# A change to a kernel

A Trainium2 kernel in Tile for eight cores. Each change is traced through the code before it is run; then its result is given, and at the end why.

## The inputs

From the reference program:

~~~python
D_MODEL = 1024
BATCH = 1
SEQ = 256
DEPTH = 1
D_MIX = D_MODEL
ATTN_HEADS = 8
HEAD_DIM = 64
D_ATTN = ATTN_HEADS * HEAD_DIM
CONV_GROUPS = 8
D_CONV = D_MIX - D_ATTN
CONV_WIDTH = 3
IDX_HEADS = 8
IDX_DIM = 64
MAX_TOPK = 256
Q_BLOCK = 128
PEER_HEADS = 8
PEER_KEYS = 128
PEER_EXPERTS = PEER_KEYS * PEER_KEYS
PEER_HALF = 128
PEER_QDIM = 2 * PEER_HALF
PEER_TOPK = 16
EPS = 1e-6
SPLITS = [D_ATTN, D_ATTN, D_ATTN, D_CONV, D_CONV, D_CONV, IDX_HEADS * IDX_DIM, IDX_DIM, IDX_HEADS]
D_IN = sum(SPLITS)
kernel_name = "hybrid_dsa_shortconv_peer_block"
_drawn_inputs = setup_float32
def setup_float32(seed: int = 0) -> dict:
    key = jax.random.key(0)
    ks = jax.random.split(key, 20)
    f32 = jnp.float32
    nrm = lambda k, shape, s: jax.random.normal(k, shape, f32) * s
    return {
        "x": nrm(ks[0], (BATCH, SEQ, D_MODEL), 1.0),
        "c": nrm(ks[1], (BATCH, D_MODEL), 1.0),
        "norm1_w": 1.0 + nrm(ks[2], (D_MODEL,), 0.02),
        "norm2_w": 1.0 + nrm(ks[3], (D_MODEL,), 0.02),
        "w_ada": nrm(ks[4], (D_MODEL, 6 * D_MODEL), D_MODEL ** -0.5),
        "b_ada": nrm(ks[5], (6 * D_MODEL,), 0.02),
        "w_in": nrm(ks[6], (D_MODEL, D_IN), D_MODEL ** -0.5),
        "q_norm_w": 1.0 + nrm(ks[7], (HEAD_DIM,), 0.02),
        "k_norm_w": 1.0 + nrm(ks[8], (HEAD_DIM,), 0.02),
        "conv_w": nrm(ks[9], (CONV_WIDTH, D_CONV), CONV_WIDTH ** -0.5),
        "conv_b": nrm(ks[10], (D_CONV,), 0.01),
        "attn_out_norm_w": 1.0 + nrm(ks[11], (D_ATTN,), 0.02),
        "conv_out_norm_w": 1.0 + nrm(ks[12], (D_CONV,), 0.02),
        "w_out": nrm(ks[13], (D_MIX, D_MODEL), D_MIX ** -0.5),
        "peer_wq": nrm(ks[14], (D_MODEL, PEER_HEADS * PEER_QDIM), D_MODEL ** -0.5),
        "peer_subkeys": nrm(ks[15], (PEER_HEADS, 2, PEER_KEYS, PEER_HALF), PEER_HALF ** -0.5),
        "peer_u": nrm(ks[16], (PEER_EXPERTS, D_MODEL), D_MODEL ** -0.5),
        "peer_v": nrm(ks[17], (PEER_EXPERTS, D_MODEL), PEER_HEADS ** -0.5),
    }
def setup_float32(seed=0):
    import zlib
    import numpy as np
    out = dict(_drawn_inputs(seed))
    spreads = {}
    factors = {'norm2_w': 10.736,
     'q_norm_w': 8.0,
     'k_norm_w': 8.0,
     'conv_b': 8.0,
     'attn_out_norm_w': 12.183,
     'conv_out_norm_w': 13.36}
    for name, (base, spread) in spreads.items():
        noise = np.random.default_rng([zlib.crc32(name.encode()), seed]).standard_normal(out[name].shape)
        drawn = base * np.exp(spread * noise) if base else spread * noise
        out[name] = __import__('jax').numpy.asarray(drawn.astype(out[name].dtype))
    for name, factor in factors.items():
        out[name] = (out[name] * factor).astype(out[name].dtype)
    return out
def setup_inputs():
    return {k: jnp.asarray(v).astype(jnp.bfloat16) for k, v in setup_float32(0).items()}
~~~

## The kernel

This version passes the check below. Parts that the changes do not touch are left out, as marked.

~~~python
import numpy as np
import concourse.bass as bass
from concourse import mybir
ALL = ("core_a", "core_b", "hbm")
BF = mybir.dt.bfloat16
F32 = mybir.dt.float32
OP = mybir.AluOpType
AF = mybir.ActivationFunctionType
AX = mybir.AxisListType
ET = mybir.EngineType
GROUPS = [list(range(8))]
EPS = 1e-6
NEG = -1e30
def input_shard_spec():
    return {
        "c": (None, ALL),
        "w_ada": (ALL, None),
        "conv_w": (None, ALL),
        "conv_b": (ALL,),
        "peer_subkeys": (ALL, None, None, None),
        "peer_u": (ALL, None),
        "peer_v": (ALL, None),
    }
def kernel(tc, ins, outs):
    with tc.manual_schedule(engines={ET.PE, ET.Activation, ET.DVE, ET.SP}):
        body(tc, ins, outs)
def body(tc, ins, outs):
    nc = tc.nc
    V, S, P, PE, SY = nc.vector, nc.scalar, nc.gpsimd, nc.tensor, nc.sync
    def bc(ap, axis, n):
        a = ap.unsqueeze(axis)
        shp = list(a.shape)
        shp[axis] = n
        return a.to_broadcast(shp)
    def gate(inst, dep):
        tc.add_manual_dep(
            inst.ins,
            dep.ins.name,
            mybir.DependencyInfo(mybir.DependencyClass.Sync, mybir.DependencyReason.DATA),
            reason="pace the loads",
        )
    def dperm(ap, k):
        return ap.rearrange("p (m k) -> p k m", k=8)[:, k]
    def exchange(stream, outs_, moves, shared_ins=()):
        with tc.collective(
            replica_groups=GROUPS, shared_outs=outs_, shared_ins=list(shared_ins), sems=1, stream=stream
        ) as cc:
            (recv,) = cc.sems
            total = 0
            start = len(nc.cur_bb.bb.instructions)
            for o, i, kw in moves:
                total += cc.remote_dma_broadcast_einops(o, i, remote_sem=recv, **kw)
            triggers = [i for i in nc.cur_bb.bb.instructions[start:] if isinstance(i, mybir.InstRemoteDMABroadcastHostgenTriggerAnt)]
            extra = dict(acquire_for_writing=list(shared_ins)) if shared_ins else {}
            cc.wait_inc(recv, total, acquire=outs_, **extra)
        return triggers[-1]
    with (
        tc.sbuf_pool(name="sb", bufs=1) as sb,
        tc.sbuf_pool(name="ur", bufs=4) as urp,
        tc.psum_pool(name="psm", bufs=4) as psm,
        tc.psum_pool(name="pst", bufs=2) as pst,
        tc.psum_pool(name="psv", bufs=2) as psv,
    ):
        pools = [sb]
        def t(shape, dt, name, tag=None):
            kw = {"tag": tag} if tag else {}
            return pools[-1].tile(shape, dt, name=name, **kw)
        early = tc.sbuf_pool(name="early", bufs=1)
        ep = early.__enter__()
        def te(shape, dt, name):
            return ep.tile(shape, dt, name=name)
        def mm_ps(name):
            return psm.tile([128, 512], F32, name=name, tag="mm")
        def ac_ps(name):
            return psv.tile([128, 512], F32, name=name, tag="acc")
        def tp_ps(name):
            return pst.tile([128, 1024], BF, name=name, tag="tp")
        c_sb = t([128, 1], BF, "c_sb")
        SY.dma_start(out=c_sb[:], in_=ins["c"][0, :].rearrange("(p o) -> p o", o=1))
        x_sb = te([128, 2, 1024], BF, "x_sb")
        for n in range(2):
            SY.dma_start(out=x_sb[:, n, :], in_=ins["x"][0][128 * n : 128 * n + 128, :])
        wada = te([128, 6144], BF, "wada")
        SY.dma_start(out=wada[:, 0:2048], in_=ins["w_ada"][:, 0:2048])
        vec = t([56, 128], BF, "vec")
        SY.dma_start(out=vec[0:48, :], in_=ins["b_ada"][:].rearrange("(k p) -> k p", p=128))
        SY.dma_start(out=vec[48:56, :], in_=ins["norm1_w"][:].rearrange("(k p) -> k p", p=128))
        pid = SY.partition_id()
        win = ins["w_in"]
        wt = te([128, 8, 520], BF, "wt")
        IQ, IK, Q, K, CC, CB, CX, VV, IW = 0, 64, 128, 192, 256, 320, 384, 448, 512
        def dyn_cols(dst, base, n):
            return SY.dma_start(
                out=wt[:, :, dst : dst + n],
                in_=win[:, bass.ds(pid * n + base, n)].rearrange("(k p) c -> p k c", p=128),
            )
        dyn_cols(IQ, 3072, 64)
        causal = np.where(np.arange(256)[None, :] <= np.arange(256)[:, None], 0.0, NEG).astype(np.float32)
        table = np.full((8, 64, 128), NEG, np.float32)
        for r in range(8):
            table[r, 0:16] = causal[16 * r : 16 * r + 16, 0:128]
            table[r, 16:32] = causal[128 + 16 * r : 144 + 16 * r, 0:128]
            table[r, 48:64] = causal[128 + 16 * r : 144 + 16 * r, 128:256]
        causal_d = nc.inline_tensor(table.reshape(512, 128), name="causal_tab")
        cneg = t([64, 128], F32, "cneg")
        SY.dma_start(out=cneg[:], in_=causal_d[bass.ds(pid * 64, 64), :])
        SY.dma_start(out=wt[:, :, IK : IK + 64], in_=win[:, 3584:3648].rearrange("(k p) c -> p k c", p=128))
        dyn_cols(IW, 3648, 1)
        d_q = dyn_cols(Q, 0, 64)
        dyn_cols(K, 512, 64)
        dyn_cols(VV, 1024, 64)
        dyn_cols(CC, 2048, 64)
        dyn_cols(CX, 2560, 64)
        dyn_cols(CB, 1536, 64)
        wq = t([128, 8, 256], BF, "wq")
        sk = t([128, 2, 128], BF, "sk")
        SY.dma_start(out=sk[:], in_=ins["peer_subkeys"][0].rearrange("h n m -> n h m"))
        SY.dma_start(out=wada[:, 2048:3584], in_=ins["w_ada"][:, 2048:3584])
        d_wq = SY.dma_start(out=wq[:], in_=ins["peer_wq"][:, bass.ds(pid * 256, 256)].rearrange("(k p) c -> p k c", p=128))
        ve2 = t([21, 128], BF, "ve2")
        V.memset(ve2[:], 0.0)
        x_own = t([32, 1024], BF, "x_own")
        for q in range(2):
            SY.dma_start(out=x_own[16 * q : 16 * q + 16, :], in_=ins["x"][0][bass.ds(pid * 16 + 128 * q, 16), :])
        wo = sb.tile([128, 8, 1024], BF, name="wo", tag="wo")
        SY.dma_start(out=wada[:, 3584:6144], in_=ins["w_ada"][:, 3584:6144])
        SY.dma_start(out=wo[:, 4:6, :], in_=ins["w_out"][512:768, :].rearrange("(k p) d -> p k d", p=128))
        d_wo = SY.dma_start(out=wo[:, 6:8, :], in_=ins["w_out"][768:1024, :].rearrange("(k p) d -> p k d", p=128))
        for g in range(2):
            SY.dma_start(
                out=wo[:, 2 * g : 2 * g + 2, :],
                in_=ins["w_out"][256 * g : 256 * g + 256, :].rearrange("(k p) d -> p k d", p=128),
            )
        v_sb = t([128, 16, 1024], BF, "v_sb")
        u_sb = [urp.tile([128, 4, 1024], BF, name=f"u_sb{g}", tag="u") for g in range(4)]
        SY.dma_start(
            out=u_sb[0][:, 0:2], in_=ins["peer_u"][0:256, :].rearrange("(i j) d -> j i d", j=128)
        )
        def load_u(b0, n):
            return [
                SY.dma_start(
                    out=u_sb[b0 // 4][32 * q : 32 * q + 32, b0 % 4 : b0 % 4 + n].rearrange("e i (b d) -> e (i b) d", b=4),
                    in_=ins["peer_u"][128 * b0 : 128 * (b0 + n), 256 * q : 256 * q + 256].rearrange("(b e) d -> e b d", e=32),
                )
                for q in range(4)
            ][0]
        d_u = {b0: load_u(b0, n) for b0, n in ((2, 2), (4, 2), (6, 1), (7, 1), (8, 2), (10, 2), (12, 2), (14, 2))}
        d_v = [
            SY.dma_start(
                out=v_sb[:, 4 * g : 4 * g + 4, :],
                in_=ins["peer_v"][512 * g : 512 * g + 512, :].rearrange("(i j) d -> j i d", j=128),
            )
            for g in range(4)
        ]
        h2 = t([128, 8, 8, 32], BF, "h2")
        xr = t([128, 8, 32], F32, "xr")
        ltrt = t([128, 2, 16, 128], BF, "ltrt")
        lt, rt = ltrt[:, 0], ltrt[:, 1]
        S.preload_act_table_set("natural_log_exp_and_others")
        idf = t([128, 128], F32, "idf")
        P.memset(idf[:], 0.0)
        P.affine_select(
            out=idf[:], in_=idf[:], compare_op=OP.not_equal, fill=1.0, base=0, pattern=[[-1, 128]], channel_multiplier=1
        )
        qa = t([128, 1280], BF, "qa")
        qb = t([64, 1280], BF, "qb")
        V.memset(qa[:], 0.0)
        V.memset(qb[:], 0.0)
        mneg = t([64, 128], BF, "mneg")
        zer = te([128, 256], BF, "zer")
        V.memset(zer[:], 0.0)
        eps_t = t([128, 1], F32, "eps_t")
        V.memset(eps_t[:], EPS)
        onesb = t([128, 128], BF, "onesb")
        V.memset(onesb[:], 1.0 / 512)
        blk64 = t([128, 128], F32, "blk64")
        V.memset(blk64[:], 0.0)
        V.memset(blk64[0:64, 0:64], 1.0 / 64)
        V.memset(blk64[64:128, 64:128], 1.0 / 64)
        up = te([64, 258], BF, "up")
        V.memset(up[:, 0:2], 0.0)
        cnb = t([64, 128], BF, "cnb")
        sel = te([128, 320], F32, "sel")
        P.memset(sel[:], 0.0)
        mask16 = t([128, 16], F32, "mask16")
        def rsqrt(out, in_, scale):
            S.activation(out, in_, AF.Ln, bias=eps_t[0 : out.shape[0]], scale=scale)
            S.activation(out, out, AF.Exp, scale=-0.5)
        def warm(n):
            ps = ac_ps(f"warm{len(warmed)}")
            warmed.append(0)
            for _ in range(n):
                PE.matmul(ps[:, 0:256], lhsT=zer[:, 0:128], rhs=zer[:], start=True, stop=True)
        warmed = []
        V.tensor_reduce(out=mask16[:], in_=idf[:].rearrange("p (h t) -> p t h", t=16), axis=AX.X, op=OP.add)
        idb = t([128, 128], BF, "idb")
        V.tensor_copy(idb[:], idf[:])
        eighth = te([16, 32], BF, "eighth")
        V.memset(eighth[:], 0.0)
        V.tensor_scalar_mul(eighth[:].rearrange("p (b two) -> p b two", two=2)[:, :, 0], idf[0:16, 0:16], 0.125)
        th = t([128, 1], F32, "th")
        silu = t([128, 1], F32, "silu")
        shl = t([128, 2], BF, "shl")
        V.tensor_scalar(out=th[:], in0=c_sb[:], scalar1=-1.0, scalar2=80.0, op0=OP.mult, op1=OP.min)
        S.activation(th[:], th[:], AF.Exp)
        V.tensor_scalar_add(th[:], th[:], 1.0)
        V.reciprocal(th[:], th[:])
        V.tensor_mul(silu[:], th[:], c_sb[:])
        V.tensor_copy(shl[:, 0:1], silu[:])
        V.tensor_sub(shl[:, 1:2], silu[:], shl[:, 0:1])
        def mod_mm(b0, n, name):
            ps = ac_ps("modps" + name)
            if b0 == 0:
                PE.matmul(ps[:, 0:32], lhsT=vec[0:16, :], rhs=eighth[:], start=True, stop=False, skip_group_check=True)
            for b in range(n):
                PE.matmul(
                    ps[:, 2 * b : 2 * b + 2], lhsT=wada[:, (b0 + b) * 128 : (b0 + b + 1) * 128], rhs=shl[:], start=(b0 > 0), stop=True, skip_group_check=(b0 == 0)
                )
            return ps
        def mod_send(ps, n, name, stream):
            part = t([128, n], F32, "modp" + name)
            last = V.tensor_reduce(
                out=part[:], in_=ps[:, 0 : 2 * n].rearrange("p (b two) -> p b two", two=2), axis=AX.X, op=OP.add
            )
            allp = t([128, 8, n], F32, "moda" + name)
            mod_triggers.append(exchange(stream, [allp[:]], [(allp[:], part[:], dict(repeat="R p f -> S p R f"))]))
            return allp, last
        def mod_sum(allp, b0, n, name):
            res = t([128, n], F32, "mod" + name)
            V.tensor_reduce(out=res[:], in_=allp[:].rearrange("p r b -> p b r"), axis=AX.X, op=OP.add)
            if b0:
                V.tensor_add(res[:], res[:], vT[:, b0 : b0 + n])
            return res
# ... lines 234 to 238 left out
        dg = te([128, 2, 2, 128], BF, "dg")
        vps = tp_ps("vps")
        PE.transpose(vps[:, 0:56], vec[:], idb[0:56, 0:56])
        vT = t([128, 56], F32, "vT")
        m1ps = mod_mm(0, 16, "1")
        def diag_hi(n):
            S.activation(dg[:, n, 0, :], idf[:], AF.Identity, scale=rr[:, n : n + 1])
        def diag_lo(n):
            V.scalar_tensor_tensor(
                out=dg[:, n, 1, :], in0=idf[:], scalar=rr[:, n : n + 1], in1=dg[:, n, 0, :], op0=OP.mult, op1=OP.subtract
            )
# ... lines 250 to 259 left out
        diag_lo(1)
        gate(d_q, m1last)
        with tc.issue_after(mod_triggers[0]):
            P.tensor_copy(cnb[:], cneg[:])
        P.dma_start(out=ve2[0:8, :], in_=ins["norm2_w"][:].rearrange("(k p) -> k p", p=128))
        P.dma_start(out=ve2[8:12, :], in_=ins["attn_out_norm_w"][:].rearrange("(k p) -> k p", p=128))
        P.dma_start(out=ve2[12:16, :], in_=ins["conv_out_norm_w"][:].rearrange("(k p) -> k p", p=128))
        P.dma_start(out=ve2[16:19, 0:64], in_=ins["conv_w"][:, :])
        P.dma_start(out=ve2[19:20, 0:64], in_=ins["conv_b"][:].rearrange("(o p) -> o p", o=1))
        P.dma_start(out=ve2[20:21, 0:64], in_=ins["q_norm_w"][:].rearrange("(o p) -> o p", o=1))
        P.dma_start(out=ve2[20:21, 64:128], in_=ins["k_norm_w"][:].rearrange("(o p) -> o p", o=1))
        V.tensor_copy(vT[:], vps[:, 0:56])
        xps = [mm_ps(f"xps{b}") for b in range(4)]
# ... lines 273 to 287 left out
        iwp = pst.tile([128, 512], F32, name="iwp", tag="tp")
# ... lines 289 to 300 left out
        def dummy(n):
            for _ in range(n):
                PE.matmul(wps_[:, 0:256], lhsT=zer[:, 0:128], rhs=zer[:], start=True, stop=True)
        def h_low(k):
            i_ = PE.matmul(p1[:, 0:256], lhsT=wt[:, k, IQ : IQ + 128], rhs=hl[:, k, :], start=False, stop=(k == 7))
            dummy(1)
            return i_
        order = (0, 2, 4, 6, 1, 3, 5, 7)
        for j, k in enumerate(order):
            xk = xps[k // 2][:, 256 * (k % 2) : 256 * (k % 2) + 256]
            S.activation(hh[:, k, 0:256], xk, AF.Identity, scale=a1[:, k : k + 1])
            V.scalar_tensor_tensor(
                out=hl[:, k, :], in0=xk, scalar=a1[:, k : k + 1], in1=hh[:, k, 0:256], op0=OP.mult, op1=OP.subtract
# ... lines 314 to 333 left out
        hlx = te([128, 2, 2, 128], BF, "hlx")
        hi, lo = hlx[:, :, 0], hlx[:, :, 1]
        p1v = p1[:, 0:256].rearrange("p (q t) -> p q t", q=2)
        iqx = t([128, 2, 2, 8, 16], BF, "iqx")
        iwx = t([128, 2], F32, "iwx")
        def bias_of(ps, m, name):
            b_ = t([m, 1], F32, name)
            V.tensor_reduce(out=b_[:], in_=ps[0:m, 256:258], axis=AX.X, op=OP.add)
            return b_
        S.activation(hi, p1v, AF.Identity, bias=b1[:])
        lo_ = V.scalar_tensor_tensor(out=lo, in0=p1v, scalar=b1[:], in1=hi, op0=OP.add, op1=OP.subtract)
        gate(d_wq, lo_)
        iw = t([128, 3], F32, "iw")
        V.tensor_copy(iw[:], iwp[:, 0:3])
        V.tensor_scalar_add(iw[:, 0:2], iw[:, 0:2], iw[:, 2:3])
        def qv(tile_):
            return tile_.rearrange("p (q s t) -> p q s t", q=2, s=8)
        a2a = dict(rearrange="R p q S t -> S p R q t")
        exchange(
            "iq",
            [iqx[64:128]],
            [
                (iqx[64:128, q], hlx[0:64, q].rearrange("p e (s t) -> p e s t", s=8), dict(rearrange="R p e S t -> S p e R t"))
                for q in (1, 0)
            ],
        )
        exchange("iw", [iwx[:]], [(iwx[:], iw[:, 0:2], dict(rearrange="R (S p) n -> S (R p) n"))])
        def proj_pass(ps, col, m, src, start, stop, ks=range(8)):
            w = 258 if src is hh else 256
            return [
                PE.matmul(
                    ps[0:m, 0:w], lhsT=wt[:, k, col : col + m], rhs=src[:, k, :], start=(start and k == 0), stop=(stop and k == 7)
                )
                for k in ks
            ]
        v2ps = tp_ps("v2ps")
        PE.transpose(v2ps[:, 0:21], ve2[:], idb[0:21, 0:21])
        p2 = mm_ps("p2")
        proj_pass(p2, Q, 128, hh, True, False)
        proj_pass(p2, Q, 128, hl, False, True)
        scps = mm_ps("scps")
        PE.matmul(scps[0:64, 0:128], lhsT=idb[0:64, 0:64], rhs=cnb[:], start=True, stop=False)
        rl = te([128, 384], F32, "rl")
        scp = {}
        for n in (1, 0):
            w = 128 * (n + 1)
            scp[n] = mm_ps(f"scp{n}")
            for i, (a, b) in enumerate(((0, 0), (0, 1), (1, 0))):
                PE.matmul(
                    scp[n][:, 0:w].rearrange("p (q t) -> p q t", t=128),
                    lhsT=iqx[64:128, n, a].rearrange("p r t -> p (r t)"),
                    rhs=hlx[64:128, 0 : n + 1, b],
                    start=(i == 0),
                    stop=(i == 2),
                )
        V.tensor_scalar_mul(
            sel[:, 80:272].rearrange("p (a x) -> p a x", x=96)[:, :, 0:16], bc(mask16[:], 1, 2), iwx[:, 1:2]
        )
        V.tensor_scalar_mul(sel[:, 0:16], mask16[:], iwx[:, 0:1])
        vB = t([128, 21], F32, "vB")
        V.tensor_copy(vB[:], v2ps[:, 0:21])
        V.tensor_scalar_mul(vB[0:64, 20:21], vB[0:64, 20:21], 0.125)
        dw = te([64, 3, 64], BF, "dw")
        for j in range(3):
            V.tensor_scalar_mul(dw[:, j, :], idf[0:64, 0:64], vB[0:64, 16 + j : 17 + j])
        b2 = bias_of(p2, 128, "b2")
        sqq = te([128, 256], F32, "sqq")
        qkb = te([128, 256], F32, "qkb")
        S.activation(sqq[:], p2[:, 0:256], AF.Square, bias=b2[:])
        V.tensor_scalar(out=rl[:, 128:384], in0=scp[1][:, 0:256], scalar1=0.0, scalar2=None, op0=OP.max)
        S.activation(rl[:, 0:128], scp[0][:, 0:128], AF.Relu)
        S.activation(qkb[:], p2[:, 0:256], AF.Identity, bias=b2[:])
        msq = pst.tile([128, 512], F32, name="msq", tag="tp")
        PE.matmul(msq[:, 0:256], lhsT=blk64[:], rhs=sqq[:], start=True, stop=True)
        for j, i in enumerate((1, 2, 0)):
            PE.matmul(
                scps[0:64, 0:128],
                lhsT=sel[:, 64 * i : 64 * i + 64],
                rhs=rl[:, 128 * i : 128 * i + 128],
                start=False,
                stop=(j == 2),
            )
        p3 = ac_ps("p3")
        proj_pass(p3, CC, 128, hh, True, True)
        rep = t([64, 2, 4, 32], BF, "rep")
        P.memset(rep[:], 0.0)
        p4 = ac_ps("p4")
        proj_pass(p4, CX, 64, hh, True, True)
        skT = t([128, 2, 128], BF, "skT")
        wqT = [sb.tile([128, 1024], BF, name=f"wqT{h}", tag=f"lr{h}") for h in range(2)]
        skp = tp_ps("skp")
        for h in range(2):
            PE.transpose(skp[:, 128 * h : 128 * h + 128], sk[:, h, :], idb[:])
        vp = mm_ps("vp")
        for n in range(2):
            for e in range(2):
                for k in range(8):
                    PE.matmul(
                        vp[:, 64 * n : 64 * n + 64],
                        lhsT=hh[:, k, 128 * n : 128 * n + 128] if e == 0 else hh[:, k, 256:257].to_broadcast([128, 128]),
                        rhs=wt[:, k, VV : VV + 64],
                        start=(e == 0 and k == 0),
                        stop=(e == 1 and k == 7),
                    )
        xo = t([128, 8, 32], F32, "xo")
        rn = te([128, 256], F32, "rn")
        qkn = te([128, 256], F32, "qkn")
        qkh = te([128, 256], BF, "qkh")
        qkl = te([128, 256], BF, "qkl")
        v_own = te([128, 2, 64], BF, "v_own")
        cc_sb = te([64, 256], F32, "cc_sb")
        cb_sb = te([64, 256], F32, "cb_sb")
        rsqrt(rn[:], msq[:, 0:256], 1.0)
        kall = t([128, 8, 256], BF, "kall", tag="kall")
        vall = t([128, 8, 128], BF, "vall")
        ycv = t([128, 9, 32], F32, "ycv")
        gath = dict(repeat="R p f -> S p R f")
        def qd(ap):
            return ap.rearrange("p r (q t) -> p r q t", q=2)
        def spread(ap):
            return ap.rearrange("p (r x) -> p r x", x=160)[:, :, 0:32].rearrange("p r (q t) -> p r q t", q=2)
        qk_trigger = []
        def send_qk():
            qk_trigger.append(exchange(
                "qk",
                [kall[:], qa[:], qb[:]],
                [
                    (spread(qa[0:64]), qv(qkh[0:64, :]), a2a),
                    (spread(qa[64:128]), qv(qkh[0:64, :]), a2a),
                    (kall[0:64], qkh[64:128, :], gath),
                    (spread(qb[:]), qv(qkl[0:64, :]), a2a),
                    (kall[64:128], qkl[64:128, :], gath),
                ],
            ))
        cps = mm_ps("cps")
        yc = te([64, 256], F32, "yc")
        cy_sb = te([64, 256], F32, "cy_sb")
        bs = {}
        cx_sb = te([64, 256], F32, "cx_sb")
        def step_b3():
            bs[3] = bias_of(p3, 128, "b3")
            S.activation(cc_sb[:], p3[0:64, 0:256], AF.Identity, bias=bs[3][0:64])
        def step_qkn():
            V.scalar_tensor_tensor(out=qkn[:], in0=qkb[:], scalar=vB[:, 20:21], in1=rn[:], op0=OP.mult, op1=OP.mult)
            S.copy(qkh[:], qkn[:])
        def step_b4():
            b4 = bias_of(p4, 64, "b4")
            S.activation(cx_sb[:], p4[0:64, 0:256], AF.Identity, bias=b4[:])
            P.tensor_mul(up[:, 2:258], cx_sb[:], cc_sb[:])
            S.copy(skT[:], skp[:, 0:256].rearrange("p (h n) -> p h n", h=2))
            S.activation(cb_sb[:], p3[64:128, 0:256], AF.Identity, bias=bs[3][64:128])
            S.copy(v_own[:].rearrange("p n c -> p (n c)"), vp[:, 0:128])
        def step_qkl():
            V.tensor_sub(qkl[:], qkn[:], qkh[:])
            send_qk()
        def step_up():
            for j in range(3):
                PE.matmul(cps[0:64, 0:256], lhsT=dw[:, j, :], rhs=up[:, j : j + 256], start=(j == 0), stop=(j == 2))
            S.copy(wqT[0][:], wqps[0][:])
            S.activation(cy_sb[:], cps[0:64, 0:256], AF.Identity, bias=vB[0:64, 19:20])
            wq_transposes(1)
            S.copy(wqT[1][:], wqps[1][:])
        vc_trigger = []
        def step_yc():
            yc_last = P.tensor_mul(yc[:], cy_sb[:], cb_sb[:])
            vc_trigger.append(exchange(
                "vc",
                [ycv[:]],
                [
                    (qd(ycv[0:64, 1:9]), qv(yc[:]), a2a),
                    (qd(ycv[64:128, 0:8]), qv(yc[:]), a2a),
                ],
            ))
        keep_ps = mm_ps("keep")
        def keep(n):
            for _ in range(n):
                PE.matmul(keep_ps[:, 0:256], lhsT=zer[:, 0:128], rhs=zer[:], start=True, stop=True)
        def wq_transposes(h):
            wp_ = tp_ps(f"wqp{h}")
            for k in range(8):
                PE.transpose(wp_[:, 128 * k : 128 * k + 128], wq[:, k, 128 * h : 128 * h + 128], idb[:])
            wqps[h] = wp_
        wqps = {}
        wqk = t([128, 8, 256], BF, "wqk")
        wqkps = {}
        def wqk_mm(k2):
            ps = mm_ps(f"wqkp{k2}")
            for kk in range(2):
                k = 2 * k2 + kk
                for h in range(2):
                    PE.matmul(
                        ps[:, 256 * kk + 128 * h : 256 * kk + 128 * h + 128],
                        lhsT=dperm(wqT[h][:], k),
                        rhs=skT[:, h, :],
                        start=True,
                        stop=True,
                    )
            wqkps[k2] = ps
        def wqk_copy(k2):
            S.copy(wqk[:, 2 * k2 : 2 * k2 + 2, :], wqkps[k2][:].rearrange("p (k n) -> p k n", k=2))
        sc = te([64, 128], F32, "sc")
        m8 = te([64, 64], F32, "m8")
        scw = te([64, 2, 128], F32, "scw")
        cur = scps[0:64, 0:128]
        for r in range(8):
            V.max(out=m8[:, 8 * r : 8 * r + 8], in_=cur)
            if r < 7:
                nxt = scw[:, r % 2, :]
                V.match_replace(out=nxt, in_to_replace=m8[:, 8 * r : 8 * r + 8], in_values=cur, imm_value=-3e38)
                cur = nxt
            if r == 0:
                S.copy(sc[:], scps[0:64, 0:128])
                step_qkn()
            if r == 1:
                step_qkl()
                step_b3()
            if r == 2:
                step_b4()
                wq_transposes(0)
                m2ps = mod_mm(16, 32, "2")
                step_up()
            if r == 4:
                m2all, m2_last = mod_send(m2ps, 32, "2", "mod2")
                gate(d_wo, m2_last)
                with tc.issue_after(qk_trigger[0]):
                    exchange("va", [vall[:]], [(vall[:], v_own[:].rearrange("p n c -> p (n c)"), gath)])
                step_yc()
            if r == 5:
                for a in range(2):
                    rep_last = V.tensor_copy(rep[32 * a : 32 * a + 32, a], bc(idb[32 * a : 32 * a + 32, 32 * a : 32 * a + 32], 1, 4))
        mb = t([64, 64], F32, "mb")
        mc = t([64, 64], F32, "mc")
        tau = t([64, 1], F32, "tau")
        for a in range(2):
            V.tensor_copy(mb[32 * a : 32 * a + 32], m8[32 - 32 * a : 64 - 32 * a, :])
        V.scalar_tensor_tensor(out=mc[:], in0=m8[:], scalar=-1e29, in1=mb[:, ::-1], op0=OP.max, op1=OP.max)
        V.tensor_reduce(out=tau[:], in_=mc[:], axis=AX.X, op=OP.min)
        V.tensor_scalar(out=mneg[:], in0=sc[:], scalar1=tau[:], scalar2=NEG, op0=OP.is_lt, op1=OP.mult)
        lg = [ac_ps(f"lg{h}") for h in range(2)]
        for h in range(8):
            a, g = h // 4, h % 4
            w = slice(160 * h - 32 * g, 160 * h - 32 * g + 128)
            PE.matmul(lg[a][:, 0:256], lhsT=qa[:, w], rhs=kall[:, h, :], start=(g == 0), stop=False, skip_group_check=True)
        for h in range(8):
            a, g = h // 4, h % 4
            w = slice(160 * h - 32 * g, 160 * h - 32 * g + 128)
            PE.matmul(lg[a][:, 0:256], lhsT=qb[:, w], rhs=kall[0:64, h, :], start=False, stop=False, skip_group_check=True)
        def out_sums(sq, name):
            ps = mm_ps("os" + name)
            for m in range(4):
                PE.matmul(ps[:, 0:32], lhsT=onesb[:], rhs=sq[:, m, :], start=(m == 0), stop=(m == 3))
            return ps
        def out_proj(yw, k0, name, ps=None, ds=range(8)):
            ps = ps or mm_ps("op" + name)
            for d in ds:
                for m in range(4):
                    PE.matmul(
                        ps[:, 32 * d : 32 * d + 32],
                        lhsT=wo[:, k0 + m, 128 * d : 128 * d + 128],
                        rhs=yw[:, m, :],
                        start=(m == 0),
                        stop=(m == 3),
                    )
            return ps
        ycs = ycv[:, 1:9, :].rearrange("p (m two) t -> p m two t", two=2)[:, :, 0, :]
        ywc = t([128, 4, 32], BF, "ywc")
        sqc = t([128, 4, 32], BF, "sqc")
        P.tensor_tensor(out=sqc[:], in0=ycs, in1=ycs, op=OP.mult)
        early.__exit__(None, None, None)
        late = tc.sbuf_pool(name="late", bufs=1, reuse_waits="tile")
        lp = late.__enter__()
        pools.append(lp)
        uT = t([128, 4, 2048, 2], BF, "uT")
        uTf = uT[:].rearrange("p k e two -> p k (e two)").bitcast(F32)
        def u_pe(i):
            up_ = psv.tile([128, 1024], BF, name=f"ups{i}", tag="acc")
            for k in range(8):
                PE.transpose(up_[:, 128 * k : 128 * k + 128], dperm(u_sb[0][:, i, :], k), idb[:])
            for e in range(2):
                S.copy(
                    uT[:, :, 128 * i : 128 * i + 128, e],
                    up_[:].rearrange("p (k two e) -> p k two e", k=4, two=2)[:, :, e],
                )
        def u_dve(i):
            src = u_sb[i // 4][:, i % 4, :].bitcast(F32)
            return V.transpose(
                out=uTf[:, :, 128 * i : 128 * i + 128].rearrange("p k (b e) -> p b k e", b=4),
                in_=src.rearrange("p (b i k) -> p b k i", b=4, k=4),
            )
        mod2 = mod_sum(m2all, 16, 32, "2")
        g1b = bc(mod2[:, 0:8], 2, 32)
        a2 = t([128, 8], F32, "a2")
        V.scalar_tensor_tensor(out=a2[:], in0=mod2[:, 16:24], scalar=1.0, in1=vB[:, 0:8], op0=OP.add, op1=OP.mult)
        nmx = t([128, 2], F32, "nmx")
        pr = t([128, 2, 256], BF, "pr")
        zz = t([128, 2], F32, "zz")
        for h in range(2):
            for a in range(2):
                PE.matmul(
                    lg[h][:, 128 * a : 128 * a + 128],
                    lhsT=rep[:, a].rearrange("p g t -> p (g t)"),
                    rhs=mneg[:],
                    start=False,
                    stop=True,
                    skip_group_check=True,
                )
            V.tensor_reduce(out=nmx[:, h : h + 1], in_=lg[h][:, 0:256], axis=AX.X, op=OP.max, negate=True)
            S.activation(pr[:, h, :], lg[h][:, 0:256], AF.Exp, bias=nmx[:, h : h + 1], accum_out=zz[:, h : h + 1])
        V.tensor_tensor(out=ywc[:], in0=ycs, in1=bc(vB[:, 12:16], 2, 32), op=OP.mult)
        xops = tp_ps("xops")
        for d in range(8):
            PE.transpose(xops[:, 32 * d : 32 * d + 32], x_own[:, 128 * d : 128 * d + 128], idb[0:32, 0:32])
        S.copy(xo[:], xops[:, 0:256].rearrange("p (d t) -> p d t", d=8))
        osc = out_sums(sqc, "c")
        opc = out_proj(ywc, 4, "c")
        g2all = sb.tile([128, 1024], F32, name="g2all", tag="kall")
        g2ps = {}
        def g2_mm(e):
            g2ps[e] = mm_ps(f"g2p{e}")
            for d in range(4):
                for c in range(2):
                    PE.matmul(
                        g2ps[e][:, 128 * d : 128 * d + 128],
                        lhsT=g2hl[:, c, 4 * e + d : 4 * e + d + 1].to_broadcast([128, 128]),
                        rhs=idb[:],
                        start=(c == 0),
                        stop=(c == 1),
                    )
        def g2_copy(e):
            S.copy(g2all[:, 512 * e : 512 * e + 512], g2ps[e][:])
        rc = t([128, 32], F32, "rc")
        rsqrt(rc[:], osc[:, 0:32], 1.0)
        pt = t([128, 4, 128], BF, "pt")
        ptps = []
        for h in range(2):
            V.reciprocal(zz[:, h : h + 1], zz[:, h : h + 1])
            V.tensor_scalar_mul(pr[:, h, :], pr[:, h, :], zz[:, h : h + 1])
            ptp = tp_ps(f"ptp{h}")
            for s in range(2):
                PE.transpose(ptp[:, 128 * s : 128 * s + 128], pr[:, h, 128 * s : 128 * s + 128], idb[:])
            ptps.append(ptp)
        V.tensor_copy(pt[:, 0:2], ptps[0][:, 0:256].rearrange("p (a b) -> p a b", a=2))
        S.copy(pt[:, 2:4], ptps[1][:, 0:256].rearrange("p (a b) -> p a b", a=2))
        def rg_mul(r_, name):
            rg = t([128, 8, 32], F32, "rg" + name)
            V.tensor_tensor(out=rg[:], in0=g1b, in1=bc(r_[:], 1, 8), op=OP.mult)
            return rg
        def op_mul(ps, rg, name):
            s_ = t([128, 8, 32], F32, "ops" + name)
            V.tensor_tensor(out=s_[:], in0=ps[:, 0:256].rearrange("p (d t) -> p d t", d=8), in1=rg[:], op=OP.mult)
            return s_
        rgc = rg_mul(rc, "c")
        ywa = t([128, 4, 32], BF, "ywa")
        sqa = t([128, 4, 32], BF, "sqa")
        for a in range(2):
            yps = ac_ps(f"yps{a}")
            for h in range(4 * a, 4 * a + 4):
                hp = 64 * (h % 2)
                hc = 32 * (h // 2 - 2 * a)
                for s in range(2):
                    PE.matmul(
                        yps[hp : hp + 64, hc : hc + 32],
                        lhsT=vall[:, h, 64 * s : 64 * s + 64],
                        rhs=pt[:, 2 * a + s, 32 * (h % 4) : 32 * (h % 4) + 32],
                        start=(s == 0),
                        stop=(s == 1),
                        tile_position=(0, hp),
                    )
            ypv = yps[:, 0:64].rearrange("p (m t) -> p m t", m=2)
            S.activation(sqa[:, 2 * a : 2 * a + 2], ypv, AF.Square)
            V.tensor_tensor(
                out=ywa[:, 2 * a : 2 * a + 2], in0=ypv, in1=bc(vB[:, 8 + 2 * a : 10 + 2 * a], 2, 32), op=OP.mult
            )
        oc = op_mul(opc, rgc, "c")
        x1c = t([128, 8, 32], F32, "x1c")
        V.tensor_tensor(out=x1c[:], in0=xo[:], in1=oc[:], op=OP.add)
        osa = out_sums(sqa, "a")
        opa = out_proj(ywa, 0, "a")
        ra = t([128, 32], F32, "ra")
        rsqrt(ra[:], osa[:, 0:32], 1.0)
        rga = rg_mul(ra, "a")
        oa = op_mul(opa, rga, "a")
        for k2 in range(4):
            wqk_mm(k2)
        wqk_copy(0)
        xg = t([128, 8, 32], F32, "xg")
        x1 = xg[:, :, 0:32]
        V.tensor_tensor(out=x1, in0=oa[:], in1=x1c[:], op=OP.add)
        sq2 = t([128, 8, 32], BF, "sq2")
        S.activation(sq2[:], x1, AF.Square, scale=0.5**0.5)
        ps2 = mm_ps("ps2")
        for d in range(8):
            PE.matmul(ps2[:, 0:32], lhsT=onesb[:], rhs=sq2[:, d, :], start=(d == 0), stop=(d == 7))
        x1a = t([128, 8, 32], F32, "x1a", tag="x1a")
        V.tensor_tensor(out=x1a[:], in0=x1, in1=bc(a2[:], 2, 32), op=OP.mult)
        g2hl = t([128, 2, 8], BF, "g2hl")
        V.tensor_copy(g2hl[:, 0], mod2[:, 24:32])
        V.tensor_sub(g2hl[:, 1], mod2[:, 24:32], g2hl[:, 0])
        r2 = t([128, 32], F32, "r2")
        rsqrt(r2[:], ps2[:, 0:32], 1.0)
        V.tensor_tensor(out=x1a[:], in0=x1a[:], in1=bc(r2[:], 1, 8), op=OP.mult)
        h2o = t([128, 256], BF, "h2o")
        h2_last = V.tensor_tensor(
            out=h2o[:].rearrange("p (d t) -> p d t", d=8), in0=x1a[:], in1=bc(mod2[:, 8:16], 2, 32), op=OP.add
# ... lines 738 to 766 left out
        for i in range(2, 7):
            u_last = u_dve(i)
            if i == 3:
                gate(d_u[7], u_last)
        wrb = urp.tile([128, 2, 8, 256], BF, name="wrb", tag="u")
        wr = [wrb[:, q] for q in range(2)]
        tailb = urp.tile([128, 4096], BF, name="tailb", tag="u")
        miscb = urp.tile([128, 4096], BF, name="miscb", tag="u")
        wxb = urp.tile([128, 2, 2048], BF, name="wxb", tag="u")
# ... lines 776 to 781 left out
        gw = sb.tile([128, 2, 16, 256], BF, name="gw", tag="wo")
        gt = gw[:, 0]
        s_sb = []
        for q in range(2):
            s = t([128, 2, 128], F32, f"s{q}")
            S.copy(s[:], sps[q][:, 0:256].rearrange("p (h n) -> p h n", h=2))
            s_sb.append(s)
        S.copy(x1s[:], xsp[:, 0:256].rearrange("p (q d) -> p q d", q=2))
        aps = {}
        def a_mm(b):
# ... lines 792 to 803 left out
        def a_gelu(b):
            return S.activation(gt[:, 2 * b : 2 * b + 2, :], aps[b][:].rearrange("p (i t) -> p i t", i=2), AF.Gelu_apprx_tanh)
        rt_ = [{}, {}]
        def one_hot(q, r, h):
            d, s = rt_[q], s_sb[q]
            dst = d["rsrc"][:, r, :] if h == 0 else d["lsrc"][:, 4 + r, :]
            P.tensor_scalar(
                out=dst,
                in0=s[:, h, :],
                scalar1=d["st"][:, h, r : r + 1],
                scalar2=d["e8"][:, h, r : r + 1],
                op0=OP.is_equal,
                op1=OP.mult,
            )
        def route_front(q):
# ... lines 819 to 832 left out
            for h in range(2):
                S.activation(e8[:, h, :], st[:, h, 0:4], AF.Exp, bias=nst[:, h : h + 1])
            for h in range(2):
                S.activation(ed[:, h, :], s[:, h, :], AF.Exp, bias=nst[:, h : h + 1])
            for r in range(4):
                for h in range(2):
# ... lines 839 to 860 left out
            zs = d["zs"] = t([128, 1], F32, f"zs{q}")
            S.activation(ez[:], v16[:], AF.Exp, bias=nst[:, 2:3], accum_out=zs[:])
            tn = t([128, 1], F32, f"tn{q}")
            yield
# ... lines 865 to 890 left out
        def w_mm(q, b, eng):
            sl = slice(64 * q, 64 * q + 64)
            if b == 0:
                wxs[q] = wxb[:, q].rearrange("p (s i e) -> p s i e", s=8, i=16)
            wps = mm_ps(f"wps{q}_{b}")
            for e in range(4):
                PE.matmul(
                    wps[:, 128 * e : 128 * e + 128], lhsT=lt[sl, 4 * b + e, :], rhs=rt[sl, 4 * b + e, :], start=True, stop=True
                )
            src = wps[:].rearrange("j (e s i) -> j s i e", e=4, s=8)
            dst = wxs[q][:, :, :, 4 * b : 4 * b + 4]
            return V.tensor_copy(dst, src) if eng is V else S.copy(dst, src)
        def w_send(q):
            return exchange(
                f"wx{q}",
                [wr[q]],
                [(wr[q], wxs[q].rearrange("j s i e -> j s (i e)"), dict(rearrange="R j S f -> S j R f"))],
            )
# ... lines 909 to 916 left out
        last0 = route_tail(0)
        gate(d_v[1], last0)
        for b in range(4):
            a_mm(b)
# ... lines 921 to 929 left out
        for b in range(6, 8):
            a_mm(b)
            a_gelu(b - 1)
            if b == 6:
                with tc.issue_after(wx_trigger):
                    last1 = route_tail(1)
                gate(d_v[2], last1)
        a_gelu(7)
        accs = {}
        def gate_mul(q):
            wg = gw[:, 1, :, 128 * q : 128 * q + 128]
            wrv = wr[q].rearrange("j r (i e) -> j i r e", i=16)
            gtv = gt[:, :, 128 * q : 128 * q + 128].rearrange("j i (r e) -> j i r e", r=8)
            wgv = wg.rearrange("j i (h r e) -> j h i r e", h=2, r=4)
            for b in range(4):
                isl = slice(4 * b, 4 * b + 4)
                for h in range(2):
                    V.tensor_tensor(out=wgv[:, h, isl], in0=wrv[:, isl, h::2], in1=gtv[:, isl, h::2], op=OP.mult)
        def v_mm(q, half, i0=0, i1=16):
            wg = gw[:, 1, :, 128 * q : 128 * q + 128]
            if i0 == 0:
                accs[q, half] = mm_ps(f"acc{q}_{half}") if q else ac_ps(f"acc{q}_{half}")
            acc = accs[q, half]
            for i in range(i0, i1):
                rhs = v_sb[:, i, :].rearrange("p (s h f) -> p h s f", s=8, h=2)[:, half]
                PE.matmul(acc[:].rearrange("p (s f) -> p s f", s=8), lhsT=wg[:, i, :], rhs=rhs, start=(i == 0), stop=(i == 15))
        outf = [tailb[:, 1024 * q : 1024 * q + 1024].rearrange("p (r h d) -> p r h d", r=8, h=2) for q in range(2)]
        g2v = g2all[:].rearrange("p (s h f) -> p h s f", s=8, h=2)
        def part_of(q, half):
            poff = 512 * (2 * q + half)
            return miscb[:, poff : poff + 512].rearrange("p (s f) -> p s f", s=8)
        def send_part(q, half):
            part = part_of(q, half)
            off = 2048 + 512 * (2 * q + half)
            prs = tailb[:, off : off + 512].rearrange("p (r d) -> p r d", r=8)
            exchange(f"out{q}{half}", [prs], [(prs, part, dict(rearrange="R p S f -> S p R f"))])
            return prs
        def v_out(q, half):
            acc = accs[q, half][:].rearrange("p (s f) -> p s f", s=8)
            V.tensor_tensor(out=part_of(q, half), in0=acc, in1=g2v[:, half], op=OP.mult)
            return send_part(q, half)
        def v_last(q, half):
            wg = gw[:, 1, :, 128 * q : 128 * q + 128]
            part = part_of(q, half)
            for c, n in enumerate((6, 2)):
                cs = slice(6 * c, 6 * c + n)
                acc = ac_ps("accl0") if c == 0 else mm_ps("accl1")
                av = acc[:, 0 : 64 * n].rearrange("p (s f) -> p s f", s=n)
                for i in range(16):
                    rhs = v_sb[:, i, :].rearrange("p (s h f) -> p h s f", s=8, h=2)[:, half, cs]
                    PE.matmul(av, lhsT=wg[:, i, :], rhs=rhs, start=(i == 0), stop=(i == 15))
                V.tensor_tensor(out=part[:, cs], in0=av, in1=g2v[:, half, cs], op=OP.mult)
            return send_part(q, half)
        def v_fin(q, half, prs, on_pe):
            dsl = slice(64 * half, 64 * half + 64)
            finb = t([128, 64], BF, f"finb{q}{half}")
            if on_pe:
                ps = mm_ps("fsum")
                PE.matmul(ps[:, 0:64], lhsT=idb[:], rhs=x1h[:], start=True, stop=False)
                PE.matmul(ps[:, 0:64], lhsT=idb[:], rhs=x1l[:], start=False, stop=False)
                for r in range(8):
                    PE.matmul(ps[:, 0:64], lhsT=idb[:], rhs=prs[:, r, :], start=False, stop=(r == 7))
                V.tensor_copy(finb[:], ps[:, 0:64])
            else:
# ... lines 994 to 997 left out
        def store(q):
            SY.dma_start(
                out=outs[0][0].rearrange("(h g a) d -> g h a d", h=2, g=2)[q],
                in_=outf[q].rearrange("p r h d -> p (r h d)"),
            )
# ... lines 1003 to 1029 left out
~~~

## The check

Each version is built for the chip and then run in the instruction-level simulator with its race detector on. The run must end, and the outputs must be finite and agree with the reference within bounds. A version can fail by a data race, a semaphore race, a deadlock, NaN or inf, wrong values, a read of memory that it has not written, or a refusal by the build. The simulator fills memory that was never written with NaN and refuses most reads of bytes that still belong to an earlier tile. Tile gives a tile its slot at its first write; tiles of one tag take their slots in the order in which the code first writes them, while other ready work may be reordered; a deadlock over slots is found when the kernel is built.

## Change 1, to the kernel above

~~~diff
--- before.py
+++ after.py
@@ -126,11 +126,8 @@
         SY.dma_start(out=wada[:, 3584:6144], in_=ins["w_ada"][:, 3584:6144])
         SY.dma_start(out=wo[:, 4:6, :], in_=ins["w_out"][512:768, :].rearrange("(k p) d -> p k d", p=128))
         d_wo = SY.dma_start(out=wo[:, 6:8, :], in_=ins["w_out"][768:1024, :].rearrange("(k p) d -> p k d", p=128))
-        for g in range(2):
-            SY.dma_start(
-                out=wo[:, 2 * g : 2 * g + 2, :],
-                in_=ins["w_out"][256 * g : 256 * g + 256, :].rearrange("(k p) d -> p k d", p=128),
-            )
+        SY.dma_start(out=wo[:, 0, :], in_=ins["w_out"][0:128, :])
+        d_wo0 = SY.dma_start(out=wo[:, 1:4, :], in_=ins["w_out"][128:512, :].rearrange("(k p) d -> p k d", p=128))
         v_sb = t([128, 16, 1024], BF, "v_sb")
         u_sb = [urp.tile([128, 4, 1024], BF, name=f"u_sb{g}", tag="u") for g in range(4)]
         SY.dma_start(
@@ -421,9 +418,7 @@
         proj_pass(p4, CX, 64, hh, True, True)
         skT = t([128, 2, 128], BF, "skT")
         wqT = [sb.tile([128, 1024], BF, name=f"wqT{h}", tag=f"lr{h}") for h in range(2)]
-        skp = tp_ps("skp")
-        for h in range(2):
-            PE.transpose(skp[:, 128 * h : 128 * h + 128], sk[:, h, :], idb[:])
+        m2ps = mod_mm(16, 32, "2")
         vp = mm_ps("vp")
         for n in range(2):
             for e in range(2):
@@ -480,7 +475,6 @@
             b4 = bias_of(p4, 64, "b4")
             S.activation(cx_sb[:], p4[0:64, 0:256], AF.Identity, bias=b4[:])
             P.tensor_mul(up[:, 2:258], cx_sb[:], cc_sb[:])
-            S.copy(skT[:], skp[:, 0:256].rearrange("p (h n) -> p h n", h=2))
             S.activation(cb_sb[:], p3[64:128, 0:256], AF.Identity, bias=bs[3][64:128])
             S.copy(v_own[:].rearrange("p n c -> p (n c)"), vp[:, 0:128])
         def step_qkl():
@@ -489,13 +483,13 @@
         def step_up():
             for j in range(3):
                 PE.matmul(cps[0:64, 0:256], lhsT=dw[:, j, :], rhs=up[:, j : j + 256], start=(j == 0), stop=(j == 2))
+            S.activation(cy_sb[:], cps[0:64, 0:256], AF.Identity, bias=vB[0:64, 19:20])
+            wq_transposes(0)
             S.copy(wqT[0][:], wqps[0][:])
-            S.activation(cy_sb[:], cps[0:64, 0:256], AF.Identity, bias=vB[0:64, 19:20])
-            wq_transposes(1)
-            S.copy(wqT[1][:], wqps[1][:])
         vc_trigger = []
         def step_yc():
             yc_last = P.tensor_mul(yc[:], cy_sb[:], cb_sb[:])
+            gate(d_wo0, yc_last)
             vc_trigger.append(exchange(
                 "vc",
                 [ycv[:]],
@@ -549,10 +543,8 @@
                 step_b3()
             if r == 2:
                 step_b4()
-                wq_transposes(0)
-                m2ps = mod_mm(16, 32, "2")
                 step_up()
-            if r == 4:
+            if r == 3:
                 m2all, m2_last = mod_send(m2ps, 32, "2", "mod2")
                 gate(d_wo, m2_last)
                 with tc.issue_after(qk_trigger[0]):
@@ -640,10 +632,16 @@
             V.tensor_reduce(out=nmx[:, h : h + 1], in_=lg[h][:, 0:256], axis=AX.X, op=OP.max, negate=True)
             S.activation(pr[:, h, :], lg[h][:, 0:256], AF.Exp, bias=nmx[:, h : h + 1], accum_out=zz[:, h : h + 1])
         V.tensor_tensor(out=ywc[:], in0=ycs, in1=bc(vB[:, 12:16], 2, 32), op=OP.mult)
+        skp = tp_ps("skp")
+        for h in range(2):
+            PE.transpose(skp[:, 128 * h : 128 * h + 128], sk[:, h, :], idb[:])
+        wq_transposes(1)
         xops = tp_ps("xops")
         for d in range(8):
             PE.transpose(xops[:, 32 * d : 32 * d + 32], x_own[:, 128 * d : 128 * d + 128], idb[0:32, 0:32])
         S.copy(xo[:], xops[:, 0:256].rearrange("p (d t) -> p d t", d=8))
+        S.copy(skT[:], skp[:, 0:256].rearrange("p (h n) -> p h n", h=2))
+        S.copy(wqT[1][:], wqps[1][:])
         osc = out_sums(sqc, "c")
         opc = out_proj(ywc, 4, "c")
         g2all = sb.tile([128, 1024], F32, name="g2all", tag="kall")
~~~

### Trace

1. Hunks in order.
 - Hunk 1: the load of `wo[:, 0:4]` is recut as `wo[:, 0, :]` (rows 0:128) plus `wo[:, 1:4, :]` (rows 128:512), the second named `d_wo0`. Tag `wo`, SP queue.
 - Hunk 2: the two `skp` transposes are removed from their early place, and `m2ps = mod_mm(16, 32, "2")` comes in before `vp`. Tags `tp` (pst, 2 slots) and `acc` (psv, 2 slots).
 - Hunk 3: `S.copy(skT...)` leaves `step_b4`.
 - Hunk 4: `step_up` now does cy_sb, `wq_transposes(0)` and the copy to `wqT[0]`; `wq_transposes(1)` and its copy leave. `gate(d_wo0, yc_last)` is added.
 - Hunk 5: the old calls to `wq_transposes(0)` and `mod_mm` leave r == 2; the send block moves from r == 4 to r == 3.
 - Hunk 6: after `ywc`, PE gets `skp`, `wq_transposes(1)`, then the existing `xops`. Activation gets the copies to `skT` and `wqT[1]` after the existing copy to `xo`.

2. Hunk 1, coverage. Does every block of `wo` still get its bytes? Blocks 4:6 and 6:8 are unchanged, block 0 gets rows 0..127, and blocks 1..3 get rows 128..511, which is 384 rows = 3 × 128 under `(k p) d -> p k d`. The destination `wo[:, 0, :]` is [128, 1024] and so is its source. The reader `out_proj(ywa, 0, "a")` uses blocks 0..3. All are written, with the same row-to-block mapping as before.

3. Hunk 4's gate. Can holding `d_wo0` for `yc_last` close a loop through the SP queue? Behind it on SP stand the loads of `u_sb` and `v_sb`. `yc_last` is `P.tensor_mul(yc[:], cy_sb[:], cb_sb[:])`. Its inputs come from p3, cps, `dw` and `up`, which depend on `wt`, whose loads precede `d_wo` on SP. `d_wo` itself waits for `m2_last`, which needs `wada[:, 2048:6144]`, and both of those loads are issued earlier on SP. `wq` is also loaded earlier, gated on `lo_`. Nothing on the way to `yc_last` uses u, v or wo, so that gate is met.

4. Hunk 2, the `acc` slots. The printed order is p3, p4, m2ps, then `lg0`, `lg1`. p3 and p4 occupy both psv slots, so the first matmul of m2ps must wait for one to be freed. What frees them? p3 is read by `bias_of(p3...)`, the copy to cc_sb and the copy to cb_sb; p4 is read by `bias_of(p4...)` and the copy to cx_sb. Does any of these stand behind work that needs a later PE instruction? The vp matmuls now follow m2ps on PE, and vp's only reader is `S.copy(v_own...)`, the line after the copy to cb_sb. The Activation instructions in front of cb_sb need scps, msq, p2, p3 and p4, all produced by PE before m2ps. The DVE instructions in front (max and match_replace for r = 0, 1, 2, qkn, qkl, the biases) read scps and earlier tiles. So PE stalls at m2ps until round r == 2, then goes on to vp and cps. This is a delay and no cycle.

5. Hunk 2, the contents of m2ps. `mod_mm(16, 32, "2")` reads `wada[:, 2048:6144]`, the columns of blocks 16..47, and writes 64 columns with `start=(b0 > 0)`, i.e. True, and `stop=True`, one matmul per column pair. Nothing accumulates between pairs, so a `start` that clears a whole bank's written-bits costs no partial sum. `mod_send(m2ps, ...)` at r == 3 reads columns 0:64, after the definition. `qk_trigger[0]` exists from r == 1, and `vall` is first read much later. The name and trigger order holds.

6. Hunk 4, `step_up`. `wq_transposes(0)` takes one `tp` slot. The earlier `tp` tiles v2ps and msq have readers `V.tensor_copy(vB[:], v2ps...)` and `rsqrt(rn[:], msq...)`, both in front of r == 0. Its own reader, `S.copy(wqT[0][:], wqps[0][:])`, follows directly. After r == 2, no printed `tp` tile remains unread.

7. Hunk 6, the `tp` slots by hand. `pst` has `bufs=2`, and each `tp_ps` tile is [128, 1024] BF, 2 KiB, one bank. The PE order is now:
 - `PE.transpose(skp[:, ...], sk[:, h, :], idb[:])`: skp takes one slot.
 - `wq_transposes(1)`: wqp1 takes the other slot.
 - `PE.transpose(xops[:, 32 * d ...], x_own...)`: xops is a third tile and needs the release of skp or wqp1.
 
 Who releases them? skp is read only by `S.copy(skT[:], skp[:, 0:256]...)`, wqp1 only by `S.copy(wqT[1][:], wqps[1][:])`. Both stand after `S.copy(xo[:], xops[:, 0:256]...)`.

8. Is the Activation order binding? `kernel` opens `tc.manual_schedule(engines={ET.PE, ET.Activation, ET.DVE, ET.SP})`, which names Activation and PE, so their printed order is taken as their queue order. The PSUM page of the Trainium skill states that ScalarE's queue is strict FIFO, so a later copy cannot pass one that is blocked at its head. The chain reads:
 - xops' first transpose on PE waits for the release of skp or wqp1.
 - That release waits for `S.copy(skT...)` or `S.copy(wqT[1]...)`.
 - Both wait in the Activation queue behind `S.copy(xo...)`.
 - `S.copy(xo...)` waits for the xops transposes.
 
 That is a closed cycle. Can PE reorder? The TensorE page lets only weight loads move ahead; matmuls start and complete in program order. In any case moving skp or wqp1 behind xops would contradict the tag's first-write order.

9. Could a slot be spared? The only `tp` tiles in the printed stretch between `wq_transposes(0)` and xops are skp and wqp1, and `bufs=2` counts the whole tag. Both are live when xops comes. Before the change skp and both wqp tiles had their copies issued in rounds r == 2, ahead of xops, so only freed slots met it. Here the copies were added one line too late, after the copy to xo. The cycle does not depend on timing or on another core.

10. Remaining places. `sk`, `wq`, `skT` and the `wqT` tiles are in `sb`, not in `early`, so `early.__exit__` does not free them before the late transposes. `wqk_mm`, which reads `skT` and `wqT`, is called further down, after the copies. The operand types of the moved copies (PSUM bf16 to SBUF bf16 on ScalarE) are unaltered. The left-out lines do not lie between the transposes of hunk 6 and its copies.

11. Weighing. The recut loads, the new gate and the early m2ps hold up. The one fault is the slot cycle of steps 7 and 8: three live tiles of a two-slot tag, with both releasing copies queued behind the consumer of the third. It holds on every schedule that keeps Activation's printed order. The forecast is a deadlock over `tp` slots, to be reported while the kernel is built. The remaining doubt is whether the manual order would let the builder move those two copies forward.

Verdict before the run: it deadlocks (chance of passing: 4 in 100).

### Result

The version deadlocked.

~~~text
concourse.bass_interp.DeadlockException: Deadlock detected!
Tile xops_780 (needed by I-781, InstMatmult from kernel.py::641) is waiting for a slot of tag 'tp' of pool 'pst' (bufs=2); all of that tag's slots are held by skp_768, wqp1_771.
If the tiles on a line above must be live at the same time, raise bufs= for their tag or give some of them another tag.
Core 0, ins I-172, InstDMACopy from kernel.py::138 deadlocked waiting for instruction I-1037, InstStreamTranspose from kernel.py::611 to complete in instruction I-172
Core 0, ins I-173, InstDMACopy from kernel.py::138 deadlocked waiting for instruction I-172, InstDMACopy from kernel.py::138 to start in instruction I-173
Core 0, ins I-174, InstDMACopy from kernel.py::138 deadlocked waiting for instruction I-173, InstDMACopy from kernel.py::138 to start in instruction I-174
Core 0, ins I-181, InstDMACopy from kernel.py::138 deadlocked waiting for instruction I-180, InstDMACopy from concourse/kernel
~~~

## Trying a fix

Steps 7 and 8 found this fault: `xops_780`, needed by I-781 at line 641, waits for a `tp` slot of `pst` (bufs=2) held by `skp_768` and `wqp1_771`. I-172 to I-174 at line 138 are loads held up downstream; the message is cut after I-181.

~~~diff
--- before.py
+++ after.py
@@ -637,10 +637,10 @@
             PE.transpose(skp[:, 128 * h : 128 * h + 128], sk[:, h, :], idb[:])
         wq_transposes(1)
+        S.copy(skT[:], skp[:, 0:256].rearrange("p (h n) -> p h n", h=2))
+        S.copy(wqT[1][:], wqps[1][:])
         xops = tp_ps("xops")
         for d in range(8):
             PE.transpose(xops[:, 32 * d : 32 * d + 32], x_own[:, 128 * d : 128 * d + 128], idb[0:32, 0:32])
         S.copy(xo[:], xops[:, 0:256].rearrange("p (d t) -> p d t", d=8))
-        S.copy(skT[:], skp[:, 0:256].rearrange("p (h n) -> p h n", h=2))
-        S.copy(wqT[1][:], wqps[1][:])
         osc = out_sums(sqc, "c")
         opc = out_proj(ywc, 4, "c")
~~~

With both copies ahead of `S.copy(xo[:], ...)`, the copy to `skT` needs only `skp` and frees a slot for `xops`; the copy to `wqT[1]` frees one for `ptp0`, and the copy to `xo` one for `ptp1`. No tile, byte of space or instruction is added. The remaining risk is a second fault hidden by the deadlock, in the later `wo` load or in left-out lines. The printed paths give no sign of one. Chance of passing: 90 in 100.

The patched version passed the check.

The run confirms that the slot cycle is gone and no second fault shows; the patched version was not run on a chip. The patch cures the fault and keeps the late transposes, the recut load and both gates. Moving one of the two copies would already free a slot for `xops`; moving both also puts the copy to `xo` behind the copy to `wqT[1]`. No run tested a hunk alone.

## Why change 1 failed

The deciding rule is Tile's: a tile takes its slot at its first write, and on an engine kept in written order a copy that frees the needed slot must not stand behind the consumer of the waiting tile. It comes from the notes on the check and from the engines named in `manual_schedule`. Before the change, the copies in round `r == 2` came ahead of `xops` and protected these lines.

On a chip. The build stops while the instructions are being ordered, so no program exists and nothing reaches a chip.

The trace in hindsight. The forecast was right, by the right cause: steps 7 and 8 decided it and hold. One clause of step 3 is false: `dw` does not depend on `wt`; it is made from `idf` and `vB`, thus from `ve2`, which `P.dma_start` loads. No printed line makes those loads wait for u, v or wo, so the conclusion of step 3 stands. Step 4's list of what the Activation instructions ahead of the copy to `cb_sb` need leaves out `scp[0]`, which the `AF.Relu` into `rl` reads; PE writes it before `m2ps` too, so that conclusion also stands.

Step 11 left as a doubt whether the builder would move the copies forward; the deadlock settles that it did not. The gate on `d_wo0` and the early `m2ps` remain in the patched version, whose pass agrees with the conclusions of steps 3 to 5.

To carry over. When the first writes or the last uses of a tag's tiles are moved, list the tiles in first-write order. For each tile beyond `bufs`, check that all uses of some tile that still holds a slot can finish without the new tile. On an engine kept in written order, none of those uses may stand behind an instruction that consumes the new tile.
